# A change to a kernel

A Trainium2 kernel in raw Bass. Each change is traced through the code before it is run; then its result is given, and at the end why.

## The inputs

From the reference program:

~~~python
D_MODEL = 1024
BATCH = 1
SEQ = 1024
DEPTH = 1
GRID_W = 64
CTX_LEN = 256
RWKV_WIDTH = 512
RWKV_HEAD = 64
RWKV_HEADS = RWKV_WIDTH // RWKV_HEAD
DECAY_LORA = 32
AAA_LORA = 32
GATE_LORA = 96
DIFF_WIDTH = D_MODEL - RWKV_WIDTH
DIFF_HEAD = 64
DIFF_HEADS = DIFF_WIDTH // (2 * DIFF_HEAD)
D_FF = 2816
CONV_W = 3
Q_BLOCK = 128
ROPE_THETA = 10000.0
NORM_EPS = 1e-6
LN_X_EPS = 64e-5
SUBLN_EPS = 1e-5
ATTN_SCALE = DIFF_HEAD ** -0.5
RWKV_SPLITS = (RWKV_WIDTH, 2 * RWKV_WIDTH, 3 * RWKV_WIDTH,
               3 * RWKV_WIDTH + DECAY_LORA, 3 * RWKV_WIDTH + DECAY_LORA + AAA_LORA)
RWKV_COLS = 3 * RWKV_WIDTH + DECAY_LORA + AAA_LORA + GATE_LORA
DIFF_QK = DIFF_HEADS * 2 * DIFF_HEAD
DIFF_V = DIFF_HEADS * 2 * DIFF_HEAD
IN_COLS = RWKV_COLS + 2 * DIFF_QK + DIFF_V
N_META = 16
FOURIER_GROUPS = 4
FOURIER_GROUP_DIM = 128
FOURIER_WIDTH = FOURIER_GROUPS * FOURIER_GROUP_DIM
CONV_HEADS = 8
CONV_HEAD_DIM = 64
CONV_WIDTH = CONV_HEADS * CONV_HEAD_DIM
CONV_TAPS = 3
def setup_inputs(seed=0):
    out = dict(first_inputs(seed))
    for name, value in second_inputs(seed + 1).items():
        if name != "x":
            out[name + "_2"] = value
    return out
def setup_inputs(seed=0):
    import zlib
    import numpy as np
    out = dict(_drawn_inputs(seed))
    spreads = {}
    factors = {'w2_fwd': 5.618,
     'a0_fwd': 8.0,
     'w2_bwd': 6.193,
     'a0_bwd': 8.0,
     'ln_x_w': 11.568,
     'ln_x_b': 29.327,
     'lam_q2': 7.03,
     'subln_w': 8.343,
     'ffn_conv_b': 3.419,
     'b_gates_2': 8.0,
     'conv_b_mix_2': 8.0,
     'g_mix_post_2': 3.672,
     'g_ffn_pre_2': 3.297,
     'conv_b_ffn_2': 7.119,
     'g_ffn_post_2': 16.993,
     'r_k': 3.762,
     'lam_k1': 2.829}
    for name, (base, spread) in spreads.items():
        noise = np.random.default_rng([zlib.crc32(name.encode()), seed]).standard_normal(out[name].shape)
        drawn = base * np.exp(spread * noise) if base else spread * noise
        out[name] = jnp.asarray(drawn.astype(out[name].dtype))
    for name, factor in factors.items():
        out[name] = (out[name] * factor).astype(out[name].dtype)
    return out
~~~

## The kernel

This version passes the check below. Parts that the changes do not touch are left out, as marked.

~~~python
import math
from contextlib import ExitStack, contextmanager
import numpy as np
import concourse.bass as bass
from concourse import mybir
ALU = mybir.AluOpType
ACT = mybir.ActivationFunctionType
AX = mybir.AxisListType
F32 = mybir.dt.float32
F32R = mybir.dt.float32r
P = 128
D = 1024
KD = D // P
SEQ = 1024
CTX = 256
ALL = CTX + SEQ
# ... lines 17 to 21 left out
KF = FF // P
# ... lines 23 to 25 left out
HEADS = 4
RWKV_COLS = 1696
CH = 64
NB = 4
BT = CH * NB
# ... lines 31 to 34 left out
    def sem(self, name):
        s = self.nc.alloc_semaphore(name)
        self.taken.append(s)
        return s
# ... lines 39 to 46 left out
def plan_params(ins):
# ... lines 48 to 70 left out
    at, col, placed = 0, {}, []
    for name, src, n in rows:
        if at // P != (at + n - 1) // P:
            at = (at // P + 1) * P
        col[name] = at
# ... lines 76 to 81 left out
    def at(name, cols, offset, dt=F32, parts=P):
        n = int(np.prod(cols))
        k.top = max(k.top, offset + 4 * n)
        return nc.alloc_sbuf_tensor_at(name, [parts] + list(cols), dt, offset=base + offset)
    k.at = at
    k.limit = nc.sbuf_usable_end - base
    k.prm = at("prm", [k.n_batches * P], 0)
# ... lines 89 to 95 left out
    k.ident = keep("ident", [P])
    k.ones = keep("ones", [P])
    k.halves = keep("halves", [P])
    k.id64 = keep("id64", [CH])
    k.mod = keep("mod", [48, 2])
# ... lines 101 to 103 left out
    k.silu_c = keep("silu_c", [KD, 2])
# ... lines 105 to 110 left out
    k.sq = at("sq", [2, ALL], FREE + 5120)
    k.dg = at("dg", [10, P], FREE + 15360)
    k.BIG = FREE + 20480
    k.SPLIT = 133248
# ... lines 115 to 127 left out
def setup_stage(nc, k):
    sem = k.sem
# ... lines 130 to 134 left out
    ps = [k.psum[:, b, 0:P] for b in range(k.n_batches)]
    with k.stage(nc) as block:
        @block.sync
        def _(sp):
            sp.wait_ge(ident_set, 1)
            for name, src, n, at in k.placed:
                b, r = at // P, at % P
                sp.dma_start(stage[r:r + n, b, :], src).then_inc(rows_landed, 16)
            for dst, src in ((k.halves, k.ins["halves_k"]), (k.id64, k.ins["id64_k"])):
                sp.dma_start(dst[:, :], src).then_inc(rows_landed, 16)
            sp.wait_ge(rows_landed, 16 * (len(k.placed) + 2))
        @block.gpsimd
        def _(pool):
            nc.gpsimd.memset(stage[:, :, :], 0.0)
            nc.gpsimd.memset(k.ident[:, :], 0.0)
            pool.drain().then_inc(ident_set, 1)
            nc.gpsimd.affine_select(out=k.ident[:, :], in_=k.ident[:, :], compare_op=ALU.not_equal, fill=1.0,
                                    base=0, pattern=[[-1, P]], channel_multiplier=1).then_inc(const_ready, 1)
        @block.tensor
        def _(pe):
            pe.wait_ge(const_ready, 1)
            pe.wait_ge(rows_landed, 16 * (len(k.placed) + 2))
            for b in range(k.n_batches):
                nc.tensor.transpose(ps[b], stage[:, b, :], k.ident[:, :]).then_inc(cols_ready, 1)
# ... lines 159 to 171 left out
        def _(act):
            act.wait_ge(cols_out, k.n_batches)
            for s, name in enumerate(("c", "c_ctx")):
                last = nc.scalar.activation(sig[:, :, s], k.prm[:, k.col[name]:k.col[name] + KD], ACT.Sigmoid)
            act.drain().then_inc(c_ready, 1)
def adaln_stage(nc, k, name, t0, t1):
    sem = k.sem
    landed = [sem(f"{name}_landed{s}") for s in range(2)]
# ... lines 180 to 182 left out
    src = k.ins["w_mod"][0].rearrange("(k p) n -> p k n", p=P)
    with k.stage(nc) as block:
        @block.sync
        def _(sp):
            def body(n, m, s):
                if not (isinstance(n, int) and n < 2):
                    sp.wait_ge(summed, n - 1)
                sp.dma_start(wbuf[:, s], src[:, :, bass.ds((n * 4 + t0) * P, 4 * P)]).then_inc(landed[s], 16)
            split_tiles(sp, groups, body)
# ... lines 192 to 204 left out
        def _(dve):
            def body(n, m, s):
                dve.wait_ge(summed, n + 1)
                for e in range(2):
                    last = nc.vector.tensor_tensor(
                        k.mod[:, bass.ds(n * 4 + t0, 4), e],
                        k.psum[:, s, e:e + 8:2],
                        k.prm[:, bass.ds(n * 4 + t0 + k.col["b_mod"], 4)], ALU.add)
                last.then_inc(kept, 1)
            split_tiles(dve, groups, body)
def load_turned(nc, k, name, srcs, dst):
    sem = k.sem
    landed = [sem(f"{name}_landed{s}") for s in range(2)]
# ... lines 218 to 222 left out
    with k.stage(nc) as block:
        @block.sync
        def _(sp):
            for n, (src, m, at, r) in enumerate(tiles):
                if n >= 2:
                    sp.wait_ge(turned, n - 1)
                sp.dma_start(rows[n % 2][0:m, :], src[r:r + m, :]).then_inc(landed[n % 2], 16)
        @block.tensor
        def _(pe):
            for n, (src, m, at, r) in enumerate(tiles):
                pe.wait_ge(landed[n % 2], 16 * (n // 2 + 1))
                if n >= 2:
                    for half in kept:
                        pe.wait_ge(half, n - 1)
                for kk in range(KD):
                    last = nc.tensor.transpose(k.psum[:, 2 * (n % 2) + kk // 4, (kk % 4) * P:(kk % 4) * P + m],
                                               rows[n % 2][0:m, kk * P:(kk + 1) * P], k.ident[0:m, 0:m])
                last.then_inc(turned, 1)
        def halves(half):
# ... lines 242 to 246 left out
        def _(dve):
            for n, out, src_ps in halves(0):
                dve.wait_ge(turned, n + 1)
                nc.vector.tensor_copy(out, src_ps).then_inc(kept[0], 1)
        @block.scalar
        def _(act):
            for n, out, src_ps in halves(1):
                act.wait_ge(turned, n + 1)
                nc.scalar.activation(out, src_ps, ACT.Copy).then_inc(kept[1], 1)
def token_scale(nc, k, name, src, N, eps, moved=None):
    sem = k.sem
    squared, added = sem(f"{name}_squared"), sem(f"{name}_added")
    summed, meaned, rooted, diags = (sem(f"{name}_{n}") for n in ("summed", "meaned", "rooted", "diags"))
    spread = sem(f"{name}_spread")
# ... lines 261 to 267 left out
        def _(sp):
            if moved:
                sp.dma_start(*moved).then_inc(transferred, 16)
                sp.wait_ge(transferred, 16)
# ... lines 272 to 319 left out
def modulate_split(nc, k, name, tiles, hi, lo):
    sem = k.sem
    scaled, shifted, high = sem(f"{name}_scaled"), sem(f"{name}_shifted"), sem(f"{name}_high")
    done = sem(f"{name}_low")
    with k.stage(nc) as block:
        @block.vector
        def _(dve):
            for n in range(len(tiles) + 1):
                if n < len(tiles):
                    kk, src, rc, oc, gain, shift = tiles[n]
# ... lines 330 to 333 left out
                if n >= 1:
                    kk, src, rc, oc, gain, shift = tiles[n - 1]
# ... lines 336 to 340 left out
        def _(act):
            for n, (kk, src, rc, oc, gain, shift) in enumerate(tiles):
                m = rc.stop - rc.start
                act.wait_ge(scaled, n + 1)
                if n >= 2:
                    act.wait_ge(done, n - 1)
                nc.scalar.activation(k.xs[n % 2][:, 4:4 + m], k.sq[:, n % 2, 0:m], ACT.Identity,
                                     bias=shift, scale=gain).then_inc(shifted, 1)
                act.wait_ge(shifted, n + 1)
                nc.scalar.activation(hi[:, kk, oc], k.xs[n % 2][:, 4:4 + m], ACT.Copy).then_inc(high, 1)
# ... lines 351 to 353 left out
        def _(dve):
            for out, a, b, one in jobs:
                nc.vector.scalar_tensor_tensor(out=out, in0=b, scalar=1.0 if one else 0.0, in1=a,
                                               op0=ALU.add, op1=ALU.mult)
def project(nc, k, name, K, hi, lo, pieces, total, weight, act_evac, dve_evac=None, store=None,
            pair_index=False, quads=None):
    sem = k.sem
# ... lines 361 to 377 left out
    with k.stage(nc) as block:
# ... lines 379 to 417 left out
        def _(act):
            def high(n, i, r):
# ... lines 420 to 423 left out
                nc.scalar.activation(k.w_hi[:, s, 0:w], k.w_raw[:, s, 0:w], ACT.Copy).then_inc(w_high, 1)
# ... lines 425 to 459 left out
def in_projection(nc, k):
# ... lines 461 to 463 left out
    first = [True]
    def rw_weight(n):
        return w_in[:, :, 1568:1696] if isinstance(n, int) and n == 13 else w_in[:, :, bass.ds(n * P, P)]
    def rw_act(act, n, m, s, acc_read, worked):
        nc.scalar.activation(k.xs[s][:, 1:1 + CTX], acc(k, s, CTX), ACT.Copy)
        nc.scalar.activation(k.xs[s][:, 2 + CTX:2 + ALL], acc(k, s, ALL)[:, CTX:ALL], ACT.Copy).then_inc(acc_read, 1)
# ... lines 470 to 485 left out
    def qkv_act(act, n, m, s, acc_read, worked):
        nc.scalar.activation(k.xs[s][:, 0:ALL], acc(k, s, ALL), ACT.Copy).then_inc(acc_read, 1)
# ... lines 488 to 495 left out
        def _(dve):
            for s in range(2):
                for c in cols:
                    nc.vector.memset(k.xs[s][:, c:c + 1], 0.0)
def first_block(nc, k):
    ins = k.ins
# ... lines 502 to 510 left out
    col = lambda n: k.prm[:, k.col[n]:k.col[n] + KD]
    gains(nc, k, "g1", [(k.scale[:, s, :], col("g_pre_mix"), k.mod[:, 8:16, s], True) for s in range(2)])
    tiles = []
    for kk in range(KD):
# ... lines 515 to 530 left out
def rwkv_memory(nc, k):
    o = [8192]
    def at(name, cols, dt=F32):
        t = k.at(name, cols, o[0], dt)
        o[0] += (4 * int(np.prod(cols)) + 31) // 32 * 32
        return t
    k.ym_at = 180032
    k.ym = k.at("mixed", [KD, SEQ], k.ym_at)
    k.lora_w = at("lora_w", [2, RW])
    k.g2_w = at("g2_w", [RW])
    k.omk = at("one_minus_k_a", [PAIRS])
# ... lines 542 to 544 left out
    k.lora = at("lora_in", [2, ALL])
    k.r, k.kx, k.v, k.kk = (at(n, [ALL]) for n in ("r_in", "k_in", "v_in", "kk"))
    k.tmp = at("tmp", [ALL])
    k.keep = at("keep", [ALL])
    k.pd = [[at(f"{n}{d}", [ALL]) for n in ("decay", "decay_before", "growth", "k_dir", "b")] for d in range(2)]
    k.yf = [at(f"y_dir{d}", [SEQ]) for d in range(2)]
    def half(d):
        cols = dict(qv=[NB, 4, CH], kb=[NB, 2, CH], m1=[NB, 2, P], atl=[6, NB, CH], a_t=[NB, CH],
# ... lines 553 to 561 left out
def rwkv_setup(nc, k):
    sem = k.sem
    landed, cleared = sem("rw_const_landed"), sem("rw_const_cleared")
    ins = k.ins
    with k.stage(nc) as block:
        @block.sync
        def _(sp):
# ... lines 569 to 571 left out
            for d, n in enumerate(("fwd", "bwd")):
                pairs += [(k.mask[d], ins["mask_k"][d]), (k.maskl[d], ins["levels_k"][d]),
                          (k.lora_w[0:32, d, :], ins[f"w2_{n}"][0]), (k.lora_w[32:64, d, :], ins[f"a2_{n}"][0])]
            for dst, src in pairs:
                sp.dma_start(dst if isinstance(dst, bass.AP) else dst[:], src).then_inc(landed, 16)
            sp.wait_ge(landed, 16 * len(pairs))
        @block.vector
        def _(dve):
            nc.vector.memset(k.g2_w[0:32, :], 0.0)
            nc.vector.memset(k.keep[:, :], 1.0)
            dve.drain().then_inc(cleared, 1)
            nc.vector.memset(k.keep[:, 0:ALL:CH], 0.0)
            c = k.col["k_a"]
            nc.vector.tensor_scalar(k.omk[:, :], k.prm[:, c:c + PAIRS], -1.0, 1.0, ALU.mult, ALU.add)
        @block.scalar
        def _(act):
            act.wait_ge(landed, 16 * 12)
            nc.scalar.activation(k.lora[0:32, 0, :], k.lora[0:32, 0, :], ACT.Tanh)
            nc.scalar.activation(k.lora[:, 1, :], k.lora[:, 1, :], ACT.Sigmoid)
def rwkv_prepare(nc, k, p):
# ... lines 592 to 597 stand in the diff
    prm = lambda n: rows_of(k, n, p)
    with k.stage(nc) as block:
        @block.sync
        def _(sp):
            for dst, n in ((k.kx, 4 + p), (k.r, p), (k.v, 8 + p)):
                sp.dma_start(dst[:, :], k.rw_dram[n]).then_inc(landed, 16)
            sp.wait_ge(landed, 48)
        @block.tensor
        def _(pe):
            def spread(out, lhs, rhs):
# ... lines 608 to 632 stand in the diff
                nc.scalar.activation(k.pd[d][1][:, :], k.pd[d][1][:, :], ACT.Exp, scale=-EM)
                act.drain()
                nc.scalar.activation(k.pd[d][0][:, :], k.pd[d][0][:, :], ACT.Exp, scale=-EM)
        @block.vector
        def _(dve):
            dve.wait_ge(landed, 48)
# ... lines 639 to 672 stand in the diff
def rwkv_scan(nc, k, p):
    S = k.rsem
    past = lambda n: not (isinstance(n, int) and n == 0)
    q0 = 5 * p
# ... lines 677 to 679 left out
    sides = lambda e: slice(64 * e, 64 * e + 64)
# ... lines 681 to 689 left out
    with k.stage(nc) as block:
        @block.vector
        def _(dve):
            def stage(q):
                dve.drain()
                for d in range(2):
# ... lines 696 to 698 left out
                    cols = bass.ds(start_col(q, d), BT)
                    pd = k.pd[d]
# ... lines 701 to 704 left out
                    nc.vector.tensor_tensor(s.kb[:, :, 1, :], v3(pd[4]), v3(pd[2]), ALU.mult).then_inc(t["staged"], 1)
            def body(q, last):
# ... lines 707 to 737 left out
                for d in range(2):
# ... lines 739 to 742 left out
                    nc.vector.tensor_tensor(s.yg[:, 1], bank[d][3][:, BT:2 * BT].rearrange("p (c n) -> p c n", c=NB),
                                            k.id64[:, :].unsqueeze(1).to_broadcast([P, NB, CH]),
                                            ALU.add).then_inc(t["g_kept"], 1)
# ... lines 746 to 773 left out
        def _(act):
# ... lines 775 to 784 left out
            def body(q, last):
# ... lines 786 to 794 left out
                for d in range(2):
                    s, t = k.dir[d], S[d]
                    act.wait_ge(t["started"], n + 1)
                    nc.scalar.activation(s.z[:, :, CH:P], bank[d][2][:, 0:BT].rearrange("p (c n) -> p c n", c=NB),
                                         ACT.Copy).then_inc(t["akv_kept"], 1)
                for level in range(5):
                    for d in range(2):
                        s, t = k.dir[d], S[d]
                        act.wait_ge(t["x_done"], n * 5 + level + 1)
                        nc.scalar.activation(s.x[:, :, :].rearrange("p c n -> p (c n)"), bank[d][0][:, 0:BT],
                                             ACT.Copy).then_inc(t["x_kept"], 1)
# ... lines 806 to 815 left out
                if past(q):
                    for d in range(2):
                        t = S[d]
                        act.wait_ge(t["y_done"], n + 1)
                        nc.scalar.activation(k.yf[d][:, bass.ds(start_col(q, d) - CTX, BT)], bank[d][1][:, 0:BT],
                                             ACT.Copy).then_inc(t["y_kept"], 1)
                else:
                    for d in range(2):
                        act.wait_ge(S[d]["y_done"], n + 1)
                        nc.scalar.activation(k.tmp[:, BT * d:BT * d + BT], bank[d][1][:, 0:BT],
                                             ACT.Copy).then_inc(S[d]["y_kept"], 1)
# ... lines 827 to 934 left out
def rwkv_finish(nc, k, p):
    sem = k.sem
    names = ("summed", "mean", "centred", "squared", "var", "var_kept", "rooted", "bonus_in", "bonus", "gate")
    summed, mean, centred, squared, var, vark, rooted, bin_, bonus, gate = (sem(f"fin{p}_{n}") for n in names)
    ps = lambda b: k.psum[:, b:b + 2, :].rearrange("p a b -> p (a b)")
# ... lines 940 to 942 left out
    prm = lambda n: rows_of(k, n, p)
    with k.stage(nc) as block:
        @block.tensor
        def _(pe):
            def spread(b, lhs, rhs):
                for j in range(2):
                    last = nc.tensor.matmul(k.psum[:, b + j, :], lhs, rhs[:, j * 512:(j + 1) * 512], start=True, stop=True)
                return last
            spread(6, k.g2_w[:, p * P:(p + 1) * P], k.lora[:, 1, main]).then_inc(gate, 1)
            pe.wait_ge(summed, 1)
            spread(0, k.halves[:, :], y).then_inc(mean, 1)
            pe.wait_ge(bin_, 1)
            spread(4, k.halves[:, :], t2).then_inc(bonus, 1)
            pe.wait_ge(squared, 1)
            spread(2, k.halves[:, :], t1).then_inc(var, 1)
        @block.scalar
        def _(act):
            act.wait_ge(centred, 1)
            nc.scalar.activation(t1[:, 0:SEQ], yb[:, :], ACT.Square).then_inc(squared, 1)
            act.wait_ge(vark, 1)
            nc.scalar.activation(k.tmp[:, 0:SEQ], t1[:, 0:SEQ], ACT.Sqrt).then_inc(rooted, 1)
        @block.vector
        def _(dve):
            nc.vector.tensor_tensor(y[:, :], y[:, :], yb[:, :], ALU.add).then_inc(summed, 1)
# ... lines 967 to 972 left out
            nc.vector.tensor_scalar(t2[:, 0:SEQ], t2[:, 0:SEQ], prm("r_k"), 0.5, ALU.mult, ALU.mult).then_inc(bin_, 1)
            dve.wait_ge(mean, 1)
            nc.vector.scalar_tensor_tensor(out=yb[:, :], in0=ps(0), scalar=-1.0 / CH, in1=y[:, :],
                                           op0=ALU.mult, op1=ALU.add).then_inc(centred, 1)
            dve.wait_ge(var, 1)
            nc.vector.tensor_scalar(t1[:, 0:SEQ], ps(2), 1.0 / CH, 64e-5, ALU.mult, ALU.add).then_inc(vark, 1)
# ... lines 979 to 987 left out
            nc.vector.tensor_tensor(yb[:, :], yb[:, :], t2[:, 0:SEQ], ALU.add)
            dve.drain()
            dve.wait_ge(gate, 1)
            nc.vector.tensor_tensor(k.ym[:, p, :], yb[:, :], ps(6), ALU.mult)
# ... lines 992 to 1000 left out
def attention_memory(nc, k):
    o = [8192]
    def at(name, cols, dt=F32):
        t = k.at(name, cols, o[0], dt)
# ... lines 1005 to 1011 stand in the diff
    k.probs = [[at(f"probs{m}_{s}", [ALL]) for m in range(2)] for s in range(2)]
    k.mixT = [at(f"probs_t{s}", [KEYT, P]) for s in range(2)]
    k.mx = [at(f"max{s}", [2]) for s in range(2)]
    k.nmx = [at(f"neg_max{s}", [2]) for s in range(2)]
    k.sums = [at(f"sums{s}", [2]) for s in range(2)]
    k.inv = [at(f"inv{s}", [2]) for s in range(2)]
    k.oT = at("o_t", [SEQ])
    k.osq = at("o_sq", [SEQ])
    k.lamr = at("lam_rows", [4, 64])
# ... lines 1021 to 1029 stand in the diff
        @block.sync
        def _(sp):
            for j, n in enumerate(names):
# ... lines 1033 to 1039 stand in the diff
            for j in range(2):
                nc.vector.tensor_tensor(k.lamp[0:1, :], k.lamr[0:1, 2 * j, :], k.lamr[0:1, 2 * j + 1, :], ALU.mult)
                dve.drain()
                nc.vector.tensor_reduce(k.lam[0:1, j:j + 1], k.lamp[0:1, :], AX.X, ALU.add)
# ... lines 1044 to 1048 left out
            nc.vector.tensor_scalar(k.lam[0:1, 5:6], k.lam[0:1, 4:5], 0.8 - 0.6, None, ALU.add)
            dve.drain().then_inc(lam1, 1)
            dve.wait_ge(spread, 1)
# ... lines 1052 to 1054 left out
        def _(act):
            act.wait_ge(dots, 1)
            nc.scalar.activation(k.lam[0:1, 2:4], k.lam[0:1, 0:2], ACT.Exp).then_inc(exps, 1)
        @block.tensor
        def _(pe):
            pe.wait_ge(lam1, 1)
            nc.tensor.matmul(k.psum[:, 0, 0:1], k.ones[0:1, :], k.lam[0:1, 5:6], start=True, stop=True).then_inc(spread, 1)
def attention_head(nc, k, h):
    sem = k.sem
# ... lines 1064 to 1074 stand in the diff
    QT = SEQ // P
    past = lambda n, least: not (isinstance(n, int) and n < least)
    score = [k.psum[:, 3 * m:3 * m + 3, :].rearrange("p a b -> p (a b)")[:, 0:ALL] for m in range(2)]
    groups = ((0, 4, 6), (4, 8, 7), (8, 10, 6))
    out = k.psum[:, 7, 0:P]
    quarters = [slice(32 * j, 32 * j + 32) for j in range(4)]
# ... lines 1081 to 1108 stand in the diff
                pe.wait_ge(mixed, n + 1)
                for j, (a, b, bank) in enumerate(groups):
                    if j == 0 and past(n, 1):
                        pe.wait_ge(flip_kept, n * 3)
# ... lines 1113 to 1116 left out
                    for t in range(a, b):
                        last = nc.tensor.transpose(k.psum[:, bank, (t - a) * P:(t - a + 1) * P],
                                                   k.probs[s][0][:, t * P:(t + 1) * P], k.ident[:, :])
# ... lines 1120 to 1126 left out
            def body(n, m, s):
                pe.wait_ge(q_staged, n + 1)
# ... lines 1129 to 1131 left out
                score_of(1, n, s)
                if past(n, 1):
                    values(n - 1, 1 - s)
# ... lines 1135 to 1149 stand in the diff
                last = nc.tensor.matmul(k.psum[:, j, :], k.ones[:, :], k.osq[:, j * 512:(j + 1) * 512],
                                        start=True, stop=True)
# ... lines 1152 to 1159 stand in the diff
                    last = nc.scalar.activation(k.turn[quarters[j ^ 1], :], src[quarters[j], :], ACT.Copy)
                last.then_inc(turned, 1)
            for j, (a, b, bank) in enumerate(((0, 4, 0), (4, 8, 1), (8, 10, 2))):
                act.wait_ge(vturned, j + 1)
                nc.scalar.activation(k.vtok[:, a:b, :].rearrange("p t n -> p (t n)"),
                                     k.psum[:, bank, 0:(b - a) * P], ACT.Copy).then_inc(vkept, 1)
            act.wait_ge(roped, 1)
# ... lines 1167 to 1173 stand in the diff
                                     scale=-scale).then_inc(negated[mp], 1)
                act.wait_ge(negated[mp], n + 1)
                nc.scalar.activation(k.probs[s][mp][:, :], score[mp], ACT.Exp, bias=k.nmx[s][:, mp:mp + 1],
                                     scale=scale, accum_out=k.sums[s][:, mp:mp + 1])
                act.drain().then_inc(exped[mp], 1)
            def body(n, m, s):
                if not (isinstance(n, int) and n == QT - 1):
# ... lines 1181 to 1190 left out
            def keep(n, s, j):
                a, b, bank = groups[j]
                act.wait_ge(flipped, n * 3 + j + 1)
                nc.scalar.activation(k.mixT[s][:, a:b, :].rearrange("p t n -> p (t n)"),
                                     k.psum[:, bank, 0:(b - a) * P], ACT.Copy).then_inc(flip_kept, 1)
            stage(0, 0)
            split_tiles(act, QT, body)
            for j in range(3):
                keep(QT - 1, (QT - 1) % 2, j)
            act.wait_ge(o_kept, QT)
            nc.scalar.activation(k.osq[:, :], k.oT[:, :], ACT.Square).then_inc(squared, 1)
            act.wait_ge(eps_added, 1)
# ... lines 1203 to 1209 stand in the diff
                dve.drain()
# ... lines 1211 to 1216 stand in the diff
                    nc.vector.tensor_reduce(k.mx[s][:, mp:mp + 1], score[mp], AX.X, ALU.max).then_inc(maxed[mp], 1)
                dve.wait_ge(exped[0], n + 1)
                nc.vector.reciprocal(k.inv[s][:, 0:1], k.sums[s][:, 0:1])
                dve.drain()
# ... lines 1221 to 1223 left out
                dve.wait_ge(exped[1], n + 1)
                nc.vector.reciprocal(k.inv[s][:, 1:2], k.sums[s][:, 1:2])
# ... lines 1226 to 1228 left out
                nc.vector.scalar_tensor_tensor(out=k.probs[s][0][:, :], in0=k.probs[s][1][:, :],
                                               scalar=k.inv[s][:, 1:2], in1=k.probs[s][0][:, :],
                                               op0=ALU.mult, op1=ALU.add).then_inc(mixed, 1)
            def keep(n, s):
                dve.wait_ge(o_done, n + 1)
# ... lines 1234 to 1245 stand in the diff
            dve.wait_ge(rooted, 1)
            nc.vector.reciprocal(k.osq[:, :], k.osq[:, :])
            dve.drain()
            nc.vector.scalar_tensor_tensor(out=k.ym[:, PAIRS + h, :], in0=k.oT[:, :], scalar=k.sub8[:, 0:1],
                                           in1=k.osq[:, :], op0=ALU.mult, op1=ALU.mult)
def attention(nc, k):
    attention_memory(nc, k)
    attention_setup(nc, k)
    for h in range(HEADS):
        attention_head(nc, k, h)
def split_resident(nc, k, name, src, hi, lo, tiles, n):
    high = k.sem(f"{name}_high")
    with k.stage(nc) as block:
        @block.scalar
        def _(act):
            for kk in range(tiles):
                nc.scalar.activation(hi[:, kk, 0:n], src[:, kk, 0:n], ACT.Copy).then_inc(high, 1)
        @block.vector
        def _(dve):
            for kk in range(tiles):
                dve.wait_ge(high, kk + 1)
                nc.vector.tensor_tensor(lo[:, kk, 0:n], src[:, kk, 0:n], hi[:, kk, 0:n].bitcast(F32), ALU.subtract)
def project_out(nc, k, name, w, hi, lo, pieces, out, n):
    wv = w.rearrange("(k p) n -> p k n", p=P)
    width = pieces[0][1]
    def evac(act, t, m, s, acc_read, worked):
        flat = out.rearrange("p k n -> p (k n)")
        dst = flat[:, bass.ds(t * out.shape[2], n)].rearrange("p (a b) -> p a b", b=width)
        nc.scalar.activation(dst, k.psum[:, 3 * s:3 * s + len(pieces), 0:width], ACT.Copy).then_inc(acc_read, 1)
# ... lines 1275 to 1277 left out
def load_resident(nc, k, name, dst, dram):
    landed = k.sem(f"{name}_landed")
    with k.stage(nc) as block:
        @block.sync
        def _(sp):
            sp.dma_start(dst, dram.rearrange("k p n -> p k n")).then_inc(landed, 16)
            sp.wait_ge(landed, 16)
# ... lines 1285 to 1287 left out
        def _(dve):
            for kk in range(KD):
                nc.vector.tensor_tensor(k.sq[:, kk % 2, 0:n], y[:, kk, 0:n], k.rbc[:, 0:n], ALU.mult)
                dve.drain()
                nc.vector.scalar_tensor_tensor(out=x[:, kk, 0:n], in0=k.sq[:, kk % 2, 0:n], scalar=gain[:, kk:kk + 1],
                                               in1=x[:, kk, 0:n], op0=ALU.mult, op1=ALU.add)
def ffn_up(nc, k, name, w, conv, bias, active_first, func, pieces, data, left):
# ... lines 1295 to 1300 left out
    def evac(act, n, m, s, acc_read, worked):
        nc.scalar.activation(k.xs[s][:, data:data + n_in].rearrange("p (a b) -> p a b", b=width),
                             k.psum[:, 3 * s:3 * s + len(pieces), 0:width], ACT.Copy).then_inc(acc_read, 1)
# ... lines 1304 to 1326 left out
def ffn_down(nc, k, name, w):
    wv = w.rearrange("(k p) n -> p k n", p=P)
    past = lambda n: not (isinstance(n, int) and n < 2)
    for half in range(2):
        sem = k.sem
        pre = f"{name}{half}_"
        landed = [sem(f"{pre}landed{s}") for s in range(2)]
        high, parts, used, total = (sem(pre + n) for n in ("high", "parts", "used", "total"))
        last_use = sem(pre + "complete")
        cols = 4 * P
        with k.stage(nc) as block:
            @block.sync
            def _(sp):
                def body(n, m, s):
                    if past(n):
                        sp.wait_ge(parts, n - 1)
                    sp.dma_start(k.w_raw[:, s, 0:cols],
                                 at_row_tile(wv, n, half * cols, cols)).then_inc(landed[s], 16)
                split_tiles(sp, KF, body)
            @block.scalar
            def _(act):
                def body(n, m, s):
                    act.wait_ge(landed[s], m * 16 + 16)
# ... lines 1350 to 1352 left out
                    nc.scalar.activation(k.g_hi[:, s, :], tile_of(k.g, n), ACT.Copy).then_inc(high, 1)
# ... lines 1354 to 1372 left out
            def _(pe):
                def body(n, m, s):
                    first, end = isinstance(n, int) and n == 0, isinstance(n, int) and n == KF - 1
# ... lines 1376 to 1390 left out
def finish_first(nc, k):
    ins = k.ins
# ... lines 1393 to 1399 left out
    col = lambda n: k.prm[:, k.col[n]:k.col[n] + KD]
# ... lines 1401 to 1424 left out
    ins = k.ins
# ... lines 1426 to 1428 left out
        def _(dve):
            nc.vector.memset(k.x2[:, :, L2:PAD2], 0.0)
            nc.vector.memset(k.rbc[:, L2:PAD2], 0.0)
# ... lines 1432 to 1465 left out
def gated_conv(nc, k):
# ... lines 1467 to 1470 left out
    tmp = k.at("gated_tmp", [PAD2], 100160)
# ... lines 1472 to 1492 left out
        def _(dve):
            nc.vector.memset(prod[:, 0:1], 0.0)
            nc.vector.memset(prod[:, 1 + L2:2 + L2], 0.0)
            nc.vector.memset(cb[:, :, L2:PAD2], 0.0)
# ... lines 1497 to 1517 left out
def fourier(nc, k):
# ... lines 1519 to 1527 left out
    sem = k.sem
    landed, chans, chans_kept, evens, even_kept, f_done, f_high, f_low = (
        sem(f"dft_{n}") for n in ("landed", "channels", "channels_kept", "positions", "even_kept", "combined",
                                  "high", "low"))
    with k.stage(nc) as block:
        @block.sync
        def _(sp):
            full = (NT2 - 1) * P
            loads = [(chan[:, :, :], k.ins["dft_channels_k"])]
            for dst, name in ((cosl, "dft_cos_k"), (sinl, "dft_sin_k")):
                loads.append((dst[:, 0:NT2 - 1, :], k.ins[name][0:full].rearrange("(t p) n -> p t n", p=P)))
                loads.append((dst[0:size[-1], NT2 - 1, :], k.ins[name][full:L2]))
            for dst, src in loads:
                sp.dma_start(dst, src).then_inc(landed, 16)
            sp.wait_ge(landed, 16 * 5)
# ... lines 1543 to 1594 left out
def merge(nc, k):
# ... lines 1596 to 1600 left out
    tmp = k.at("merged_tmp", [PAD2], 79232 + 12576)
# ... lines 1602 to 1608 left out
    def evac(act, n, i, r, acc_read, worked):
        s = r % 2
        src = k.psum[:, 3 * s:3 * s + 3, 0:PIECE2]
# ... lines 1612 to 1628 left out
    sem = k.sem
# ... lines 1630 to 1636 left out
        def _(pe):
            for t in range(NT):
                if t >= 2:
                    for half in kept:
                        pe.wait_ge(half, t - 1)
                for kk in range(KD):
                    last = nc.tensor.transpose(k.psum[:, 2 * (t % 2) + kk // 4, (kk % 4) * P:(kk % 4 + 1) * P],
                                               x[:, kk, t * P:(t + 1) * P], k.ident[:, :])
                last.then_inc(turned, 1)
        @block.vector
        def _(dve):
            for t in range(NT):
                dve.wait_ge(turned, t + 1)
                if t >= 2:
                    dve.wait_ge(stored[t % 2], 16 * (t // 2))
                nc.vector.tensor_copy(rows[t % 2][:, 0:512], k.psum[:, 2 * (t % 2), :]).then_inc(kept[0], 1)
        @block.scalar
        def _(act):
            for t in range(NT):
                act.wait_ge(turned, t + 1)
                if t >= 2:
                    act.wait_ge(stored[t % 2], 16 * (t // 2))
                nc.scalar.activation(rows[t % 2][:, 512:D], k.psum[:, 2 * (t % 2) + 1, :], ACT.Copy).then_inc(kept[1], 1)
        @block.sync
        def _(sp):
            for t in range(NT):
                for half in kept:
                    sp.wait_ge(half, t + 1)
                sp.dma_start(k.out[0, t * P:(t + 1) * P, :], rows[t % 2][:, :]).then_inc(stored[t % 2], 16)
            for s in range(2):
                sp.wait_ge(stored[s], 16 * (NT // 2))
def program(nc, ins, out):
    k = Kit()
    k.ins = ins
    with ExitStack() as ctx:
        k.nc, k.taken = nc, []
        k.lasting = lambda n: ctx.enter_context(nc.semaphore(n))
        k.placed, k.col, k.n_batches = plan_params(ins)
        memory(nc, k)
        k.psum = ctx.enter_context(nc.psum_tensor("psum", [P, 8, 512], F32))
        kind = "Internal"
        k.rw_dram = nc.dram_tensor("rw_scratch", [14, P, ALL], F32, kind=kind).ap()
        k.qkv_dram = nc.dram_tensor("qkv_scratch", [12, P, ALL], F32, kind=kind).ap()
# ... lines 1680 to 1732 left out
def kernel(**inputs):
# ... lines 1734 to 1736 left out
    arrays, ins = {}, {}
    for name, a in [(n, inputs[n]) for n in _INS] + list(tables().items()):
        a = np.ascontiguousarray(a)
        arrays[f"in_{name}"] = a
        ins[name] = nc.dram_tensor(f"in_{name}", a.shape, mybir.dt.from_np(a.dtype), kind="ExternalInput").ap()
# ... lines 1742 to 1745 left out
~~~

## The check

Each version is built for the chip and then run in the instruction-level simulator with its race detector on. The run must end, and the outputs must be finite and agree with the reference within bounds. A version can fail by a data race, a semaphore race, a deadlock, NaN or inf, wrong values, a read of memory that it has not written, or a refusal by the build. The simulator fills memory that was never written with NaN and refuses most reads of bytes that still belong to an earlier tile.

## Change 1, to the kernel above

~~~diff
--- before.py
+++ after.py
@@ -592,6 +592,7 @@
     sem = k.sem
     landed = sem(f"prep{p}_landed")
     sq, sums, root, unit = (sem(f"prep{p}_{n}") for n in ("squared", "sums", "rooted", "scaled"))
+    factor, b_made, scaled = (sem(f"prep{p}_{n}") for n in ("factor", "b_made", "k_scaled"))
     zs, za, gates, cum = (sem(f"prep{p}_{n}") for n in ("z", "za", "gates", "cumulated"))
     ps = [k.psum[:, 3 * s:3 * s + 3, :].rearrange("p a b -> p (a b)") for s in range(2)]
     pieces = [(0, 512), (512, 512), (1024, 256)]
@@ -608,25 +609,26 @@
                 for c, m in pieces:
                     last = nc.tensor.matmul(out[:, c:c + m], lhs, rhs[:, c:c + m], start=True, stop=True)
                 return last
+            pe.wait_ge(sq, 1)
+            spread(ps[0], k.halves[:, :], k.tmp).then_inc(sums, 1)
             for d in range(2):
                 if d == 1:
                     pe.wait_ge(gates, 1)
+                spread(ps[1], k.lora_w[32:64, d, p * P:(p + 1) * P], k.lora[32:64, 0, :]).then_inc(za, 1)
+                if d == 0:
+                    pe.wait_ge(root, 1)
+                else:
+                    pe.wait_ge(gates, 2)
                 spread(ps[0], k.lora_w[0:32, d, p * P:(p + 1) * P], k.lora[0:32, 0, :]).then_inc(zs, 1)
-                if d == 1:
-                    pe.wait_ge(gates, 2)
-                spread(ps[1], k.lora_w[32:64, d, p * P:(p + 1) * P], k.lora[32:64, 0, :]).then_inc(za, 1)
-            pe.wait_ge(gates, 3)
-            pe.wait_ge(sq, 1)
-            spread(ps[0], k.halves[:, :], k.tmp).then_inc(sums, 1)
         @block.scalar
         def _(act):
+            act.wait_ge(sums, 1)
+            nc.scalar.activation(k.tmp[:, :], ps[0][:, 0:ALL], ACT.Sqrt).then_inc(root, 1)
             for d, n in enumerate(("fwd", "bwd")):
+                act.wait_ge(za, d + 1)
+                nc.scalar.activation(k.pd[d][4][:, :], ps[1][:, 0:ALL], ACT.Sigmoid, bias=prm(f"a0_{n}")).then_inc(gates, 1)
                 act.wait_ge(zs, d + 1)
                 nc.scalar.activation(k.pd[d][1][:, :], ps[0][:, 0:ALL], ACT.Sigmoid, bias=prm(f"w0_{n}")).then_inc(gates, 1)
-                act.wait_ge(za, d + 1)
-                nc.scalar.activation(k.pd[d][4][:, :], ps[1][:, 0:ALL], ACT.Sigmoid, bias=prm(f"a0_{n}")).then_inc(gates, 1)
-            act.wait_ge(sums, 1)
-            nc.scalar.activation(k.tmp[:, :], ps[0][:, 0:ALL], ACT.Sqrt).then_inc(root, 1)
             for d in range(2):
                 act.wait_ge(cum, d + 1)
                 nc.scalar.activation(k.pd[d][2][:, :], k.pd[d][0][:, :], ACT.Exp, scale=EM)
@@ -639,34 +641,36 @@
             nc.vector.tensor_scalar(k.kk[:, :], k.kx[:, :], prm("k_k"), None, ALU.mult)
             dve.drain()
             nc.vector.tensor_tensor(k.tmp[:, :], k.kk[:, :], k.kk[:, :], ALU.mult).then_inc(sq, 1)
+            dve.wait_ge(root, 1)
+            nc.vector.tensor_scalar(k.tmp[:, :], k.tmp[:, :], 1e-12, None, ALU.max)
+            dve.drain()
+            nc.vector.reciprocal(k.tmp[:, :], k.tmp[:, :])
+            dve.drain()
+            nc.vector.tensor_tensor(k.kk[:, :], k.kk[:, :], k.tmp[:, :], ALU.mult).then_inc(unit, 1)
             for d in range(2):
-                dve.wait_ge(gates, 2 * d + 1)
+                dve.wait_ge(gates, 2 * d + 2)
                 f = slice(None) if d == 0 else slice(None, None, -1)
                 nc.vector.tensor_tensor_scan(k.pd[d][0][:, f], k.keep[:, :], k.pd[d][1][:, f], 0.0,
                                              ALU.mult, ALU.add)
                 dve.drain()
                 nc.vector.tensor_tensor(k.pd[d][1][:, :], k.pd[d][0][:, :], k.pd[d][1][:, :], ALU.subtract).then_inc(cum, 1)
-                dve.wait_ge(gates, 2 * d + 2)
-                nc.vector.tensor_scalar(k.pd[d][3][:, :], k.pd[d][4][:, :], prm("k_a"), k.omk[:, p:p + 1],
-                                        ALU.mult, ALU.add)
-                dve.drain()
-                nc.vector.tensor_tensor(k.pd[d][3][:, :], k.pd[d][3][:, :], k.kx[:, :], ALU.mult)
-            dve.wait_ge(root, 1)
-            nc.vector.tensor_scalar(k.tmp[:, :], k.tmp[:, :], 1e-12, None, ALU.max)
-            dve.drain()
-            nc.vector.reciprocal(k.tmp[:, :], k.tmp[:, :])
-            dve.drain()
-            nc.vector.tensor_tensor(k.kk[:, :], k.kk[:, :], k.tmp[:, :], ALU.mult)
             dve.drain()
             for d in range(2):
                 first, second = k.pd[d][3], k.pd[d][4]
+                if d:
+                    dve.wait_ge(scaled, 1)
+                nc.vector.tensor_scalar(k.tmp[:, :], second[:, :], prm("k_a"), k.omk[:, p:p + 1],
+                                        ALU.mult, ALU.add).then_inc(factor, 1)
+                nc.vector.tensor_tensor(first[64:P, :], second[64:P, :], k.kk[64:P, :], ALU.mult).then_inc(b_made, 1)
                 nc.vector.tensor_tensor(second[0:64, :], second[0:64, :], k.kk[0:64, :], ALU.mult)
-                nc.vector.tensor_tensor(k.tmp[64:P, :], second[64:P, :], k.kk[64:P, :], ALU.mult)
-                dve.drain()
-                nc.vector.tensor_copy(second[64:P, :], first[64:P, :])
-                dve.drain()
-                nc.vector.tensor_copy(first[64:P, :], k.tmp[64:P, :])
-                dve.drain()
+        @block.gpsimd
+        def _(pool):
+            for d in range(2):
+                first, second = k.pd[d][3], k.pd[d][4]
+                pool.wait_ge(factor, d + 1)
+                nc.gpsimd.tensor_tensor(first[0:64, :], k.tmp[0:64, :], k.kx[0:64, :], ALU.mult)
+                pool.wait_ge(b_made, d + 1)
+                nc.gpsimd.tensor_tensor(second[64:P, :], k.tmp[64:P, :], k.kx[64:P, :], ALU.mult).then_inc(scaled, 1)
 def hold(pe, passed, sem, value):
     pe.wait_ge(sem, value)
     pe.sem_inc(passed, 1)
@@ -1005,7 +1009,8 @@
         o[0] += (4 * int(np.prod(cols)) + 31) // 32 * 32
         return t
     k.cos, k.sin = at("rope_cos", [SEQ]), at("rope_sin", [SEQ])
-    k.qT, k.kT, k.vT = at("q_t", [SEQ]), at("k_t", [ALL]), at("v_t", [ALL])
+    k.heads_in = [[at(f"{n}_t{s}", [m]) for n, m in (("q", SEQ), ("k", ALL), ("v", ALL))] for s in range(2)]
+    k.mod_w = k.at("mod_w", [2, KD, 4 * P], k.SPLIT)
     k.turn = at("half_turned", [SEQ])
     k.vtok = at("v_tokens", [KEYT, P])
     k.qs = [at(f"q_tile{s}", [P]) for s in range(2)]
@@ -1021,9 +1026,16 @@
     k.lamp = at("lam_products", [64])
     k.sub8 = at("subln_gain", [1])
     assert o[0] <= k.SPLIT, o[0]
+def head_loads(k, h):
+    src = k.ins["w_mod"][0].rearrange("(k p) n -> p k n", p=P)
+    q, key, v = k.heads_in[h % 2]
+    c = (16 + 8 * h) * P
+    return ([(q[:, :], k.qkv_dram[h][:, CTX:ALL]), (key[:, :], k.qkv_dram[4 + h]), (v[:, :], k.qkv_dram[8 + h])],
+            [(k.mod_w[:, g], src[:, :, c + g * 4 * P:c + (g + 1) * 4 * P]) for g in range(2)])
 def attention_setup(nc, k):
     sem = k.sem
     landed, dots, exps, lam1, spread = (sem(f"lam_{n}") for n in ("landed", "dots", "exps", "one", "spread"))
+    head_landed = sem("head0_landed")
     ins = k.ins
     names = ("lam_q1", "lam_k1", "lam_q2", "lam_k2")
     with k.stage(nc) as block:
@@ -1033,7 +1045,11 @@
                 sp.dma_start(k.lamr[0:1, j, :], ins[n]).then_inc(landed, 16)
             sp.dma_start(k.cos[:, :], ins["cos_k"]).then_inc(landed, 16)
             sp.dma_start(k.sin[:, :], ins["sin_k"]).then_inc(landed, 16)
+            inputs, weights = head_loads(k, 0)
+            for dst, src in inputs + weights:
+                sp.dma_start(dst, src).then_inc(head_landed, 16)
             sp.wait_ge(landed, 96)
+            sp.wait_ge(head_landed, 16 * 5)
         @block.vector
         def _(dve):
             dve.wait_ge(landed, 96)
@@ -1064,11 +1080,10 @@
     pre = f"at{h}_"
     landed, turned, roped, vturned, vkept, scaled = (sem(pre + n) for n in
                                                      ("landed", "turned", "roped", "v_turned", "v_kept", "rotated"))
-    q_staged, mixed, mod_landed, mod_summed = (sem(pre + n) for n in ("q_staged", "mixed", "mod_landed", "mod_summed"))
+    q_staged, mixed, mod_kept, mod_summed = (sem(pre + n) for n in ("q_staged", "mixed", "mod_kept", "mod_summed"))
     scores, maxed, negated, exped = ([sem(f"{pre}{n}{mp}") for mp in range(2)] for n in
                                      ("scores", "maxed", "negated", "exped"))
-    mod_w = k.at(f"mod_w{h}", [2, KD, 4 * P], k.SPLIT)
-    mod_src = k.ins["w_mod"][0].rearrange("(k p) n -> p k n", p=P)
+    qT, kT, vT = k.heads_in[h % 2]
     flipped, flip_kept, o_done, o_kept = (sem(pre + n) for n in ("flipped", "flip_kept", "o_done", "o_kept"))
     squared, meaned, eps_added, rooted = (sem(pre + n) for n in ("squared", "meaned", "eps_added", "rooted"))
     scale = 64.0 ** -0.5
@@ -1081,28 +1096,36 @@
     with k.stage(nc) as block:
         @block.sync
         def _(sp):
-            for dst, n, cols in ((k.qT, h, slice(CTX, ALL)), (k.kT, 4 + h, slice(0, ALL)), (k.vT, 8 + h, slice(0, ALL))):
-                sp.dma_start(dst[:, :], k.qkv_dram[n][:, cols]).then_inc(landed, 16)
-            for g in range(2):
-                c = (16 + 4 * (2 * h + g)) * P
-                sp.dma_start(mod_w[:, g], mod_src[:, :, c:c + 4 * P]).then_inc(mod_landed, 16)
-            sp.wait_ge(landed, 48)
+            if h + 1 < HEADS:
+                inputs, weights = head_loads(k, h + 1)
+                for dst, src in inputs:
+                    sp.dma_start(dst, src).then_inc(landed, 16)
+                sp.wait_ge(mod_summed, 1)
+                for dst, src in weights:
+                    sp.dma_start(dst, src).then_inc(landed, 16)
+                sp.wait_ge(landed, 16 * 5)
         @block.tensor
         def _(pe):
-            pe.wait_ge(landed, 48)
             for j, (a, b, bank) in enumerate(((0, 4, 0), (4, 8, 1), (8, 10, 2))):
                 for t in range(a, b):
                     last = nc.tensor.transpose(k.psum[:, bank, (t - a) * P:(t - a + 1) * P],
-                                               k.vT[:, t * P:(t + 1) * P], k.ident[:, :])
+                                               vT[:, t * P:(t + 1) * P], k.ident[:, :])
                 last.then_inc(vturned, 1)
+            for g in range(2):
+                for j in range(4):
+                    for kk in range(KD):
+                        last = nc.tensor.matmul(k.psum[:, 3 + g, 2 * j:2 * j + 2], k.mod_w[:, g, kk, j * P:(j + 1) * P],
+                                                k.silu_c[:, kk, :], start=(kk == 0), stop=(kk == KD - 1))
+            last.then_inc(mod_summed, 1)
             pe.wait_ge(vkept, 3)
             pe.wait_ge(roped, 1)
+            pe.wait_ge(mod_kept, 1)
             def score_of(mp, n, s):
                 if past(n, 1):
                     pe.wait_ge(exped[mp], n)
                 r = slice(64 * mp, 64 * mp + 64)
                 for c, w in ((0, 512), (512, 512), (1024, 256)):
-                    last = nc.tensor.matmul(score[mp][:, c:c + w], k.qs[s][r, :], k.kT[r, c:c + w],
+                    last = nc.tensor.matmul(score[mp][:, c:c + w], k.qs[s][r, :], kT[r, c:c + w],
                                             start=True, stop=True)
                 last.then_inc(scores[mp], 1)
             def flip(n, s):
@@ -1135,15 +1158,6 @@
             split_tiles(pe, QT, body)
             flip(QT - 1, (QT - 1) % 2)
             values(QT - 1, (QT - 1) % 2)
-            for mp in range(2):
-                pe.wait_ge(exped[mp], QT)
-            pe.wait_ge(mod_landed, 32)
-            for g in range(2):
-                for j in range(4):
-                    for kk in range(KD):
-                        last = nc.tensor.matmul(k.psum[:, 3 + g, 2 * j:2 * j + 2], mod_w[:, g, kk, j * P:(j + 1) * P],
-                                                k.silu_c[:, kk, :], start=(kk == 0), stop=(kk == KD - 1))
-            last.then_inc(mod_summed, 1)
             pe.wait_ge(o_kept, QT)
             pe.wait_ge(squared, 1)
             for j in range(2):
@@ -1152,8 +1166,7 @@
             last.then_inc(meaned, 1)
         @block.scalar
         def _(act):
-            act.wait_ge(landed, 48)
-            for i, src in enumerate((k.qT[:, :], k.kT[:, CTX:ALL])):
+            for i, src in enumerate((qT[:, :], kT[:, CTX:ALL])):
                 if i:
                     act.wait_ge(scaled, 1)
                 for j in range(4):
@@ -1167,7 +1180,7 @@
             def stage(n, s):
                 if past(n, 2):
                     act.wait_ge(scores[1], n - 1)
-                nc.scalar.activation(k.qs[s][:, :], k.qT[:, bass.ds(n * P, P)], ACT.Copy).then_inc(q_staged, 1)
+                nc.scalar.activation(k.qs[s][:, :], qT[:, bass.ds(n * P, P)], ACT.Copy).then_inc(q_staged, 1)
             def exponent(mp, n, s):
                 act.wait_ge(maxed[mp], n + 1)
                 nc.scalar.activation(k.nmx[s][:, mp:mp + 1], k.mx[s][:, mp:mp + 1], ACT.Copy,
@@ -1203,7 +1216,7 @@
             nc.scalar.activation(k.osq[:, :], k.osq[:, :], ACT.Sqrt).then_inc(rooted, 1)
         @block.vector
         def _(dve):
-            for i, (dst, src) in enumerate(((k.qT, k.qT[:, :]), (k.kT, k.kT[:, CTX:ALL]))):
+            for i, (dst, src) in enumerate(((qT, qT[:, :]), (kT, kT[:, CTX:ALL]))):
                 dve.wait_ge(turned, i + 1)
                 nc.vector.tensor_tensor(k.turn[:, :], k.turn[:, :], k.sin[:, :], ALU.mult)
                 nc.vector.tensor_tensor(src, src, k.cos[:, :], ALU.mult)
@@ -1211,6 +1224,13 @@
                 nc.vector.tensor_tensor(src, src, k.turn[:, :], ALU.add)
                 dve.drain().then_inc(scaled, 1)
             dve.drain().then_inc(roped, 1)
+            dve.wait_ge(mod_summed, 1)
+            for g in range(2):
+                t = 16 + 4 * (2 * h + g)
+                b = k.col["b_mod"] + t
+                for e in range(2):
+                    nc.vector.tensor_tensor(k.mod[:, t:t + 4, e], k.psum[:, 3 + g, e:e + 8:2], k.prm[:, b:b + 4], ALU.add)
+            dve.drain().then_inc(mod_kept, 1)
             def body(n, m, s):
                 for mp in range(2):
                     dve.wait_ge(scores[mp], n + 1)
@@ -1234,12 +1254,6 @@
                 nc.vector.tensor_copy(k.oT[:, bass.ds(n * P, P)], out).then_inc(o_kept, 1)
             split_tiles(dve, QT, body)
             keep(QT - 1, (QT - 1) % 2)
-            dve.wait_ge(mod_summed, 1)
-            for g in range(2):
-                t = 16 + 4 * (2 * h + g)
-                b = k.col["b_mod"] + t
-                for e in range(2):
-                    nc.vector.tensor_tensor(k.mod[:, t:t + 4, e], k.psum[:, 3 + g, e:e + 8:2], k.prm[:, b:b + 4], ALU.add)
             dve.wait_ge(meaned, 1)
             nc.vector.tensor_scalar(k.osq[:, :], k.psum[:, 0:2, :].rearrange("p a b -> p (a b)"), 1.0 / P, 1e-5,
                                     ALU.mult, ALU.add).then_inc(eps_added, 1)
~~~

### Trace

1. The diff in order, facts only:
   - Prepare names: three new semaphores `factor`, `b_made`, `scaled`.
   - Prepare PE/ACT: the `sums` product moves first, the a-gate comes before the decay gate, PE gains a wait on `root`, and its waits on `gates` change. This uses PSUM banks 0-2 (`ps[0]`) and 3-5 (`ps[1]`).
   - Prepare DVE/Pool: normalisation of `k.kk` moves up. The swap through copies becomes direct writes into `pd[d][3]` and `pd[d][4]`, half of them on GpSimd, with `k.tmp` as factor.
   - Attention memory: `heads_in` holds two sets of q/k/v, and one `k.mod_w` sits at `SPLIT`.
   - `head_loads` and setup: five DMAs for head 0 on `head_landed`.
   - Head: sync prefetches h+1. PE does the modulation sums in banks 3 and 4 at the start. `mod_kept` replaces `mod_landed`. The tail block on PE and on DVE is gone.

2. Semaphore names. Existing `unit` is already named `prep{p}_scaled`; the new `scaled` is `prep{p}_k_scaled`, so there is no clash. `unit` is incremented and nobody waits on it, which blocks nothing.

3. Prepare, PSUM banks 0-2. PE waits `sq` 1 and writes `ps[0]`. ACT waits `sums` 1, reads it and increments `root`. PE writes zs for d=0 only after `pe.wait_ge(root, 1)`. ACT reads that and brings `gates` to 2. PE's d=1 zs follows `pe.wait_ge(gates, 2)`. Each overwrite is behind its reader.

4. Banks 3-5. The za of d=0 is the first use in this stage. ACT's read raises `gates` to 1, and the d=1 za waits `gates` 1. ACT's increments come in the order a0, w0, a1, w1, giving 1 to 4. Could `gates` already be 2 at PE's wait for 1? Yes, but the counter only grows and ACT is strict FIFO, so the first read is still finished.

5. Cycle test. DVE gives `sq` before waiting `root`; PE gives `sums` before waiting `root`; ACT gives `root` before waiting `za`. PE's za d=0 stands before its root wait. DVE waits `gates` 2, then 4, before `cum`, and ACT waits `cum` only after all four gates. No cycle.

6. `k.tmp` up to the normalisation. DVE writes squares, PE reads them, and ACT overwrites after `sums`, by when the matmuls have ended. DVE takes the maximum after `root`, with drains between maximum, reciprocal and product. The later factor write to `k.tmp` stands behind the scan loop's drains, and the `k.kk` result is settled by them too.

7. d=0 tail. `wait_ge(gates, 2)` and `wait_ge(gates, 4)` have been passed, so both `pd[d][4]` are written by ACT. DVE writes `k.tmp` and increments `factor` to 1; writes `first[64:P]` and increments `b_made` to 1; then rewrites `second[0:64]`. Pool after `factor` 1 reads `k.tmp[0:64]` and writes `first[0:64]`. After `b_made` 1 it writes `second[64:P]`. Could Pool overwrite `second[64:P]` under a DVE reader? Its two readers are the factor op and the b op, and both increments have been waited for. The third DVE op touches only rows 0-63.

8. DVE neighbours: the factor op reads `second[0:64]`, and two instructions later the same rows are overwritten. This is write-after-read in one in-order stream, with another full op between; the later op does not read the factor op's output. The b op's output is not read by the third op either. The missing drains therefore leave no read-after-write.

9. d=1. DVE overwrites `k.tmp` only after `scaled` 1, attached to Pool's second op. Is Pool's first op, which carries no increment, then finished with `k.tmp[0:64]`? The Trainium skill's page on the GPSIMD engine says that consecutive Pool instructions are no barrier between cores, but that completion needs all eight cores, idle ones included. Each core takes instructions in order, so all have passed op 1 when op 2 signals. The two Pool ops share no written rows: op 2 reads rows 64-127 of `k.tmp` and `k.kx`, never op 1's output. `factor` and `b_made` cannot reach 2 before `scaled` is 1, so each wait has one meaning.

10. Values. Before: `pd3=(pd4*k_a+omk)*kx`, with the lower product `pd4*kk` swapped into `pd3[64:]`. Now rows 0-63 of `first` are factor*kx and rows 64-127 are pd4*kk; `second` has the reverse. These are the same numbers. Pool operands are all SBUF, and each DVE input pair starts on the same partition (64 or 0). Pool reads `k.kx` behind `factor`, which is behind DVE's `landed` 48.

11. Do Pool's last write and the undrained last DVE write reach the scan safely? `split_resident` and the last op of `rwkv_finish` also end a stage without an increment, so the stage boundary carries completion; its body, `k.stage`, is left out.

12. Attention space, from 8192: cos/sin 8192, two sets 28672, turn 4096, vtok 5120, q tiles 1024, probs 20480, mixT 10240, eight small 256, oT and osq 8192, lamr 1024, lamp 256, sub8 32. The sum is 87584, ending at 95776, far under 133248. `mod_w` is 2·8·512·4 = 32768, ending at 166016, below `ym_at` 180032.

13. Who writes the head inputs? Head 0: setup issues five DMAs on `head_landed` and waits 80. Heads 1-3: the preceding head's sync writes set `(h+1)%2` and waits `landed` 80, the full total. That set was last used by head h-1, a closed stage. The removed `landed` waits on PE and ACT are thus replaced by sync's wait plus the stage end, as in `load_resident`. For h=3 sync issues nothing, and nobody waits on `landed`.

14. `mod_w` reuse. Sync waits `mod_summed` 1 before the weight DMAs. That increment is on the last of 64 matmuls, and PE completes in program order, so all reads are over. Column start is (16+8h)·128+512g, equal to the old formula; the last end is 48·128 = 6144.

15. Banks 3 and 4. The transposes use banks 0-2, which ACT empties; the sums use 3 and 4. Scores later cover banks 0-5. PE waits `vkept` 3 for 0-2 and `mod_kept` 1, raised by a DVE drain after the last read of 3 and 4. The four j groups in one bank run one after another, so `start` clears bits only of finished groups and leaves data in place.

16. Head cycle test. DVE needs `turned` from ACT and then `mod_summed`; PE gives `mod_summed` before waiting `vkept`, `roped` and `mod_kept`. ACT needs `scaled` from DVE, then `vturned`, which PE gives without waiting. DVE raises `roped` before waiting for the sums. It closes.

17. Removed waits: `exped[mp]` at `QT`. The norm matmuls overwrite banks 0 and 1, which held score 0. PE still waits `squared`, which ACT issues after every exponent and its drain; DVE's maxima precede those exponents through `maxed`. So the readers are finished.

18. Forecast. No fault follows from the printed lines. The riskiest new access is DVE's second write of `k.tmp` against Pool's reads, closed by `dve.wait_ge(scaled, 1)`; next is the prefetch into `mod_w`, closed by `sp.wait_ge(mod_summed, 1)`. What remains open is the unseen stage body and the unseen buffers' names. The version is expected to pass.

Verdict before the run: it passes the check (chance of passing: 88 in 100).

### Result

The version failed with a data race.

~~~text
RaceCondition: Single-core race (core 0)
WRITE(b0_2298) without proper synchronization with prior op READ(b0_2298) which is DVE instruction #214, but this WRITE is only synchronized with DVE instructions through #213.
Prior Instruction I-2459 : DVE TensorScalarPtr out=[dt.float32@tmp_2292_set:[[1280, 128], [1, 1280]]] in=[dt.float32@b0_2298_set:[[1280, 128], [1, 1280]], dt.float32@prm_49_set+116:[[768, 128], [1, 1]], dt.float32@one_minus_k_a_2281_set:[[4, 128], [1, 1]]] op0=AluOpType.mult reverse0=False op1=AluOpType.add reverse1=False apply_transpose=False is_tensor_scalar_addr=False is_scalar_tensor_tensor=False is_tensor_tensor_scan=False negate_second_output=False  update:S[prep0_factor]++1
Current Instruction I-2461 : DVE TensorTensor out=[dt.float32@b0_2298_set:[[1280, 64], [1, 1280]]] in=[dt.float32@b0_2298_set:[[1280, 64], [1, 1280]], dt.float32@kk_2291_set:[[1280, 64], [1, 1280]]] op=AluOpType.mult 
~~~

## Trying a fix

The message concerns `b0`, that is `k.pd[0][4]`, called `second` in `rwkv_prepare`. The prior read, DVE #214, is I-2459: the new factor op, which reads all 128 rows of `second`, writes `k.tmp` and raises `prep0_factor`. I-2461 is the in-place product on `second[0:64]`; it is ordered only behind DVE #213. The op between them raises `b_made`, but DVE waits for neither increment and does not drain. Step 8 saw this pair and wrongly let program order settle write-after-read. The change set it off by reading rows 0-63 in the factor op directly before their overwrite. A repair must complete that read before the write. A drain there serves both directions, leaving `factor` and `b_made` free to release Pool early. No other printed pair in the changed code shows the slip.

~~~diff
--- before.py
+++ after.py
@@ -663,4 +663,5 @@
                                         ALU.mult, ALU.add).then_inc(factor, 1)
                 nc.vector.tensor_tensor(first[64:P, :], second[64:P, :], k.kk[64:P, :], ALU.mult).then_inc(b_made, 1)
+                dve.drain()
                 nc.vector.tensor_tensor(second[0:64, :], second[0:64, :], k.kk[0:64, :], ALU.mult)
         @block.gpsimd
~~~

The drain completes the factor and b ops before rows 0-63 of `second` are overwritten, for both values of `d`. It waits on no other engine, so it adds no cycle, count or space. Pool's reads of `k.tmp` remain guarded by `scaled`, whose increment on the second Pool op follows the first. The run stopped in the first prepare stage, so a fault in the Pool tail, the unseen stage body or the attention prefetch could still show. Chance of passing: 83 in 100.

The patched version passed the check.

The report names only the pair for `d` equal to 0, and the run bears that cause out; the same drain covers the like pair for `d` equal to 1. The run also shows that no race there hid another one that this check finds; it was not run on a chip. The patch cures the fault by ordering the read before the overwrite. The drain also waits for the b op, whose bytes the third op does not touch. One slip in the cause: "directly before their overwrite" is false, since the b op stands between.

## Why change 1 failed

The race report supplies the rule of this check: a VectorE write over bytes that an earlier VectorE instruction reads needs a drain, or a wait that covers that read, whatever the queue order. Before the change, the drain after the old factor op protected these lines.

A chip would likely be unharmed: on the Trainium skill's VectorE page, an instruction whose first SBUF input starts in another quadrant is held until earlier ones finish, and the b op starts at partition 64. The page calls this a model.

The trace in hindsight. Step 8 went wrong. It found the exact pair and closed it with "This is write-after-read in one in-order stream, with another full op between". It cited no page for that, though being issued earlier does not show that an op has finished.

The code before the change pointed the other way. The old tail drained between `nc.vector.tensor_copy(second[64:P, :], first[64:P, :])` and the write of `first[64:P, :]`, which is a write-after-read pair. Checking each removed drain against the new reader of `second` would have shown the gap.

Step 18 repeated the error in "No fault follows". Step 12's sum is complete, since `attention_memory` is printed whole between the kernel and the diff, and `k.lam` is not allocated in it. The counts of 64 matmuls and 6144 columns hold as well. The patched version passed with those parts unaltered.

To carry over. When a change puts a reader of a buffer ahead of a later write to the same bytes on the same VectorE queue, look between them for a drain or for a wait that covers the reader. Write-after-read counts for this race check, and an unrelated instruction between does not satisfy it.
